# Two-layer transformer block with convolution, two attentions, FFN and gated output

A Trainium2 kernel in raw Bass, and a series of changes to it. Each change is traced through the code, then its result is given.

The kernel runs one sequence of 1024 tokens through normalisation, convolution, sliding-window attention, a second attention with a forget bias, an FFN and a gated output, with features on the partitions. The sync engine streams 201 weight units into `raw`, and gpsimd splits each into a rounded part `whi` and a remainder `wlo` over two slots. The tensor engine forms each product from three matmuls (`whi`·hi, `whi`·lo, `wlo`·hi) into the two halves `bank[0]` and `bank[1]`, while the scalar and vector engines evacuate them and split the next operands the same way. Dependencies are carried by counting semaphores: `tile_done` and `tile_out` for the banks, `w_hi` and `w_lo` for weights, and one set per norm and per attention. Many loops are `Fori` loops whose counters enter the wait values, and small Python loops are unrolled inside them.

## The inputs

The reference program's inputs, by name, type and shape:

~~~text
x: float32 [1, 1024, 1024]
norm_g: float32 [1, 1024]
w_in: float32 [1, 1024, 8704]
conv_w: float32 [1, 3, 1024]
q_norm_g: float32 [1, 64]
k_norm_g: float32 [1, 64]
sinks: float32 [1, 16]
w_conv_out: float32 [1, 1024, 1024]
w_attn_out: float32 [1, 1024, 1024]
gate_b: float32 [1, 2048]
w_out: float32 [1, 1024, 1024]
p_2: float32 [1, 1, 1024, 256]
attn_w_in_2: float32 [1, 1024, 3088]
attn_b_f_2: float32 [1, 16]
attn_w_out_2: float32 [1, 1024, 1024]
ssm_w_in_2: float32 [0, 1024, 6176]
ssm_conv_w_2: float32 [0, 4, 4096]
ssm_conv_b_2: float32 [0, 4096]
ssm_dt_bias_2: float32 [0, 32]
ssm_A_log_2: float32 [0, 32]
ssm_D_2: float32 [0, 32]
ssm_norm_w_2: float32 [0, 2048]
ssm_w_out_2: float32 [0, 2048, 1024]
ln_mix_g_2: float32 [1, 1024]
ln_mix_b_2: float32 [1, 1024]
ffn_w_up_2: float32 [1, 1024, 5632]
ffn_conv_w_2: float32 [1, 3, 2816]
ffn_conv_b_2: float32 [1, 2816]
ffn_w_down_2: float32 [1, 2816, 1024]
ln_ffn_g_2: float32 [1, 1024]
ln_ffn_b_2: float32 [1, 1024]
ple_w_proj_2: float32 [1, 256, 1024]
ple_w_gate_2: float32 [1, 1024, 1024]
ple_b_gate_2: float32 [1, 1024]
~~~

## The kernel

This version passes the check below. Parts that the changes do not touch are left out, as marked.

~~~python
from contextlib import ExitStack
from types import SimpleNamespace
import numpy as np
import concourse.bass as bass
import concourse.mybir as mybir
F32 = mybir.dt.float32
F32R = mybir.dt.float32r
ALU = mybir.AluOpType
ACT = mybir.ActivationFunctionType
AX = mybir.AxisListType.X
P = 128
D = 1024
S = 1024
KT = D // P
HALF = 512
DH = 64
NPAIR = 8
NB = S // P
FFN = 2816
FT = FFN // P
NGRP = FT // 2
PLE_KT = 2
NEG = -1e30
SCALE = DH ** -0.5
ALPHA = 2.0 ** 0.25
RMS_EPS, LN_EPS = 1e-6, 1e-5
U_CONV = 0
U_MIX = U_CONV + 4 * KT
U_SWA = U_MIX + 2 * KT
SWA_KV = 2 + 4 * 3
U_AOUT = U_SWA + 2 * SWA_KV
U_OUT = U_AOUT + KT
U_F = U_OUT + KT
U_FOX = U_F + 1
U_FOUT = U_FOX + 3 * NPAIR
U_FFN = U_FOUT + KT
U_PLE = U_FFN + 6 * NGRP
U_GATE = U_PLE + 2
U_END = U_GATE + KT
T_FFN = U_FFN
T_PLE = T_FFN + 12 * NGRP
T_GATE = T_PLE + KT
T_END = T_GATE + KT
C_NORM = 0
C_CONV = C_NORM + KT
C_QG = C_CONV + 3 * KT
C_KG = C_QG + 1
C_GATEB = C_KG + 1
C_FCW = C_GATEB + 2 * KT
C_FCB = C_FCW + 3 * FT
C_LN1G = C_FCB + FT
C_LN1B = C_LN1G + KT
C_LN2G = C_LN1B + KT
C_LN2B = C_LN2G + KT
C_PLEB = C_LN2B + KT
C_BF = C_PLEB + KT
C_SINK = C_BF + 1
N_COLS = C_SINK + 2 * NPAIR
def attention_plan(window):
    steps, chunks, ends = [], [], []
    for hh in range(2):
        for qb in range(NB):
            k0 = max(0, qb - 1) * P if window else 0
            w = (qb + 1) * P - k0
            s = len(steps)
            steps.append((hh, qb, k0, w))
            for c in range(0, w, HALF):
                chunks.append((s, c, min(HALF, w - c), c == 0, c + HALF >= w))
            ends.append(len(chunks))
    return steps, chunks, ends
def build(nc, xT, weights, cols, pT, out, t_scr, g_scr, c_scr):
    ctx = ExitStack()
    with ctx:
        top = [0]
        base = -(-nc.sbuf_base // 32) * 32
        def fixed(name, shape, dt):
            n = int(np.prod(shape[1:])) * 4
            t = nc.alloc_sbuf_tensor_at(name, [P, *shape[1:]], dt, offset=base + top[0])
            top[0] += -(-n // 32) * 32
            return t
# ... lines 81 to 105 left out
        def overlay(at, *specs):
            top[0] = at
            made = [fixed(*x) for x in specs]
            assert top[0] <= total, (top[0], total)
            return made
# ... lines 111 to 138 left out
        def psum(name, n):
            return ctx.enter_context(nc.psum_tensor(name, [P, n], F32))
        bank = [psum(f"bank{h}", HALF) for h in range(2)]
        score = [psum(f"score{s}", S) for s in range(2)]
        flip = psum("flip", HALF)
        pv = psum("pv", HALF)
        def sem(name):
            return ctx.enter_context(nc.semaphore(name))
        cols_in = sem("cols_in")
        const_made = sem("const_made")
        raw_in = [sem(f"raw_in{b}") for b in range(2)]
        w_hi = sem("w_hi")
        w_lo = sem("w_lo")
        tile_done = [sem(f"tile_done{h}") for h in range(2)]
        tile_out = [sem(f"tile_out{h}") for h in range(2)]
        def norm_sems(n):
            return SimpleNamespace(**{k: sem(f"{n}_{k}") for k in (
                "x_in", "acc", "mean", "centred", "sq", "sq_used", "std", "rstd", "y", "yb", "hi", "lo")})
        def att_sems(n):
            return SimpleNamespace(**{k: sem(f"{n}_{k}") for k in (
                "scored", "max", "neg_max", "exp", "sink", "total", "inv", "prob", "flipped", "hi", "lo", "pv",
                "fold", "o", "og", "o_hi", "o_lo", "q_raw", "q_sq", "q_ms", "q_std", "q_rstd", "q_n", "q_hi", "q_lo",
                "v_flip", "v_hi", "v_lo", "g_out", "c_in")})
        n0, n1, n2 = norm_sems("n0"), norm_sems("n1"), norm_sems("n2")
        sw, fx = att_sems("sw"), att_sems("fx")
        conv_step = sem("conv_step")
        conv_o = sem("conv_o")
        conv_hi = sem("conv_hi")
        conv_lo = sem("conv_lo")
        mix_done = sem("mix_done")
        t_stored = sem("t_stored")
        mt_in = [sem(f"mt_in{s}") for s in range(2)]
        mg_in = [sem(f"mg_in{s}") for s in range(2)]
        m_sum = sem("m_sum")
        m_hi = sem("m_hi")
        m_lo = sem("m_lo")
        x_in = [sem(f"x_in_{s}") for s in range(2)]
        x_hi = sem("x_hi")
        x_lo = sem("x_lo")
        f_step = sem("f_step")
        c_stored = sem("c_stored")
        z_part = sem("z_part")
        ffn_pad = sem("ffn_pad")
        up_conv = sem("up_conv")
        up_gelu = sem("up_gelu")
        up_prod = sem("up_prod")
        up_hi = sem("up_hi")
        up_lo = sem("up_lo")
        z_alpha = sem("z_alpha")
        p_in = sem("p_in")
        ple_hi = sem("ple_hi")
        ple_lo = sem("ple_lo")
        g_done = sem("g_done")
        g_sum = sem("g_sum")
        out_stored = sem("out_stored")
        passed = sem("passed")
        def settler(engine):
            def settle():
                engine.sem_inc(passed, 1)
            return settle
        block = ctx.enter_context(nc.Block())
        def hs(h):
            return slice(h * HALF, (h + 1) * HALF)
        def col(c):
            return cst[:, bass.ds(c, 1)] if not isinstance(c, int) else cst[:, c:c + 1]
        s_steps, s_chunks, s_ends = attention_plan(True)
        f_steps, f_chunks, f_ends = attention_plan(False)
        NST, NGR = len(s_steps), 4
        NCS, NCF = len(s_chunks), len(f_chunks)
        @block.sync
        def _(sp):
            for b in range(2):
                sp.dma_start(raw[b][:], weights[0, :, hs(b)]).then_inc(raw_in[b], 16)
            with sp.Fori(1, U_END) as u:
                for b in range(2):
                    sp.wait_ge(w_lo, u * 2 + (b - 1))
                    sp.dma_start(raw[b][:], weights[u, :, hs(b)]).then_inc(raw_in[b], 16)
        @block.gpsimd
        def _(pool):
            nc.gpsimd.memset(ident[:], 0.0).then_inc(const_made, 1)
            nc.gpsimd.memset(mask_f[:], 0.0).then_inc(const_made, 1)
            nc.gpsimd.memset(head_mean[:], 0.0).then_inc(const_made, 1)
            nc.gpsimd.memset(feat_mean[:], 1.0 / D).then_inc(const_made, 1)
            pool.wait_ge(const_made, 4)
            nc.gpsimd.affine_select(out=ident[:], in_=ident[:], compare_op=ALU.not_equal, fill=1.0, base=0,
                                    pattern=[[-1, P]], channel_multiplier=1).then_inc(const_made, 1)
            nc.gpsimd.affine_select(out=mask_f[:, 0:P], in_=mask_f[:, 0:P], compare_op=ALU.is_gt, fill=NEG, base=0,
                                    pattern=[[1, P]], channel_multiplier=-1).then_inc(const_made, 1)
            nc.gpsimd.affine_select(out=mask_f[:, P:2 * P], in_=mask_f[:, P:2 * P], compare_op=ALU.is_ge, fill=NEG,
                                    base=0, pattern=[[-1, P]], channel_multiplier=1).then_inc(const_made, 1)
            pool.wait_ge(const_made, 7)
            for h in range(2):
                nc.gpsimd.memset(head_mean[h * DH:(h + 1) * DH, h * DH:(h + 1) * DH], 1.0 / DH).then_inc(const_made, 1)
            pool.wait_ge(const_made, 9)
            nc.gpsimd.tensor_scalar(ident_r[:], ident[:], 1.0, 1.0, ALU.mult, ALU.mult).then_inc(const_made, 1)
            nc.gpsimd.tensor_scalar(mask_r[:], mask_f[:], 1.0, 1.0, ALU.mult, ALU.mult).then_inc(const_made, 1)
            nc.gpsimd.memset(eps_rms[:], RMS_EPS).then_inc(const_made, 1)
            nc.gpsimd.memset(eps_ln[:], LN_EPS).then_inc(const_made, 1)
            settle = settler(pool)
            def split(u, slot, freed):
                for b in range(2):
                    if freed is not None and b == 0:
                        pool.wait_ge(tile_done[1], freed)
                    pool.wait_ge(raw_in[b], u * 16 + 16)
                    settle()
                    hi, lo = whi[slot][:, 4 * b:4 * b + 4, :], wlo[slot][:, 4 * b:4 * b + 4, :]
                    src = raw[b][:].rearrange("p (k c) -> p k c", c=P)
                    nc.gpsimd.tensor_scalar(hi, src, 1.0, 1.0, ALU.mult, ALU.mult).then_inc(w_hi, 1)
                    pool.wait_ge(w_hi, u * 2 + (b + 1))
                    nc.gpsimd.tensor_tensor(lo, src, hi.bitcast(F32), ALU.subtract).then_inc(w_lo, 1)
            split(0, 0, None)
            split(1, 1, None)
            assert (U_FFN + 4 - 2) % 2 == 1
            with pool.Fori(0, (U_FFN + 4 - 3) // 2) as it:
                for c in range(2):
                    split(it * 2 + (2 + c), c, it * 2 + (1 + c))
            u = U_FFN + 3
            split(u, u % 2, u - 1)
            freed = (-1, 0, 1, 2, 3, 4)
            with pool.Fori(0, NGRP - 1) as it:
                for c in range(6):
                    split(it * 6 + (U_FFN + 4 + c), (U_FFN + c) % 2, it * 12 + (T_FFN + 4 + freed[c]))
            t = T_FFN + 4 + 12 * (NGRP - 1)
            for c, freed in enumerate((t - 4, t, t + 4, t + 8)):
                u = U_FFN + 4 + 6 * (NGRP - 1) + c
                split(u, u % 2, freed)
            for c in range(KT):
                u = U_GATE + c
                split(u, u % 2, (T_PLE + 4, T_PLE + 8)[c] if c < 2 else T_GATE + c - 1)
        @block.tensor
        def _(pe):
            def product(psum_ap, w, hi, lo, kts, wk, h):
                n = len(kts)
                for i, (kt, k) in enumerate(zip(kts, wk)):
                    for j, (ws, a) in enumerate(((whi, hi), (whi, lo), (wlo, hi))):
                        last = nc.tensor.matmul(psum_ap, ws[w][:, k, :], a[:, kt, hs(h)],
                                                start=(i == 0 and j == 0), stop=(i == n - 1 and j == 2))
                return last
            def tile(u, t, slot, hi, lo):
                pe.wait_ge(w_lo, u * 2 + 2)
                for h in range(2):
                    pe.wait_ge(tile_out[h], t)
                    product(bank[h][:], slot, hi, lo, range(KT), range(KT), h).then_inc(tile_done[h], 1)
            def quarter_tiles(u, t, slot, hi, lo, kts):
                pe.wait_ge(w_lo, u * 2 + 2)
                for m in range(4):
                    for h in range(2):
                        pe.wait_ge(tile_out[h], t + m)
                        product(bank[h][:], slot, hi, lo, kts, (2 * m, 2 * m + 1), h).then_inc(tile_done[h], 1)
            def norm(ns, mean):
                if mean:
                    for h in range(2):
                        if h == 0:
                            pe.wait_ge(ns.acc, 2 * KT)
                        nc.tensor.matmul(score[0][:, hs(h)], feat_mean[:], acc[:, hs(h)],
                                         start=True, stop=True).then_inc(ns.mean, 1)
                for j in range(KT):
                    pe.wait_ge(ns.sq, j + 1)
                    for h in range(2):
                        last = nc.tensor.matmul(score[1][:, hs(h)], feat_mean[:], sq[j % 2][:, hs(h)],
                                                start=(j == 0), stop=(j == KT - 1))
                    last.then_inc(ns.sq_used, 1)
            def head_norm(at, n):
                for h in range(2):
                    pe.wait_ge(at.q_sq, n * 2 + (h + 1))
                    nc.tensor.matmul(score[0][:, hs(h)], head_mean[:], s_sq[:, hs(h)],
                                     start=True, stop=True).then_inc(at.q_ms, 1)
            def flip_v(at, src, n, seen, ready):
                for h in range(2):
                    pe.wait_ge(tile_out[h], ready)
                    if h == 0:
                        pe.wait_ge(at.lo, n)
                    else:
                        pe.wait_ge(at.v_lo, seen)
                    for b in range(4):
                        last = nc.tensor.transpose(flip[:, b * P:(b + 1) * P],
                                                   src[:, (4 * h + b) * P:(4 * h + b + 1) * P], ident[:])
                    last.then_inc(at.v_flip, 1)
# ... lines 317 to 377 left out
            for kv in range(2):
# ... lines 379 to 384 left out
                with pe.Fori(0, 2) as it:
                    for pp in range(2):
# ... lines 387 to 392 left out
                        tile(it * 6 + (u + 2), it * 6 + (u + 2), u % 2, a_hi, a_lo)
                        pe.wait_ge(sw.q_lo, it * 2 + (n + 1))
                        attention(sw, (s_steps, s_chunks, s_ends), sq_hi, sq_lo, sk_hi, sk_lo, sv, (sp0, sp1),
                                  (sph0, sph1), (spl0, spl1), it * (2 * NST) + pair * NST,
                                  it * (2 * NCS) + pair * NCS, it * (2 * NGR) + pair * NGR)
            pe.wait_ge(sw.o_lo, NPAIR)
            with pe.Fori(0, KT // 2) as j:
                for c in range(2):
                    tile(j * 2 + (U_AOUT + c), j * 2 + (U_AOUT + c), (U_AOUT + c) % 2, b_hi, b_lo)
            pe.wait_ge(m_lo, 2 * KT)
            with pe.Fori(0, KT // 2) as j:
                for c in range(2):
                    tile(j * 2 + (U_OUT + c), j * 2 + (U_OUT + c), (U_OUT + c) % 2, a_hi, a_lo)
            pe.wait_ge(x_lo, 2 * KT)
            tile(U_F, U_F, U_F % 2, b_hi, b_lo)
            with pe.Fori(0, NPAIR // 2) as it:
                for pp in range(2):
# ... lines 410 to 412 left out
                    flip_v(fx, f_o, it * (2 * NCF) + pp * NCF, it * 4 + (2 * pp + 1), it * 6 + (u + 3))
                    pe.wait_ge(fx.v_lo, it * 4 + (2 * pp + 2))
                    attention(fx, (f_steps, f_chunks, f_ends), fq_hi, fq_lo, fk_hi, fk_lo, fv, (fp0, fp1),
                              (fph0, fph1), (fpl0, fpl1), it * (2 * NST) + pp * NST,
                              it * (2 * NCF) + pp * NCF, it * (2 * NGR) + pp * NGR)
            pe.wait_ge(fx.o_lo, NPAIR)
            with pe.Fori(0, KT // 2) as j:
                for c in range(2):
                    tile(j * 2 + (U_FOUT + c), j * 2 + (U_FOUT + c), (U_FOUT + c) % 2, a_hi, a_lo)
            norm(n1, True)
            pe.wait_ge(n1.lo, KT)
            def up(u, t):
                for c in range(4):
                    tile(u + c, t + c, (U_FFN + c) % 2, b_hi, b_lo)
            def down(u, t, group_parity, seen):
                pe.wait_ge(up_lo, seen)
                for q in range(2):
                    quarter_tiles(u + q, t + 4 * q, (U_FFN + q) % 2, a_hi, a_lo, (2 * group_parity, 2 * group_parity + 1))
            up(U_FFN, T_FFN)
            with pe.Fori(0, (NGRP - 1) // 2) as it:
                for g in range(2):
                    u, t = U_FFN + 4 + 6 * g, T_FFN + 4 + 12 * g
                    up(it * 12 + u, it * 24 + t)
                    down(it * 12 + (u + 4), it * 24 + (t + 4), g, it * 8 + 4 * (g + 1))
            down(U_PLE - 2, T_PLE - 8, (NGRP - 1) % 2, 4 * NGRP)
            pe.wait_ge(ple_lo, PLE_KT)
            for q in range(2):
                quarter_tiles(U_PLE + q, T_PLE + 4 * q, (U_PLE + q) % 2, p_hi, p_lo, range(PLE_KT))
            norm(n2, True)
            pe.wait_ge(n2.lo, KT)
            for j in range(KT):
                tile(U_GATE + j, T_GATE + j, (U_GATE + j) % 2, a_hi, a_lo)
        @block.scalar
        def _(act):
            settle = settler(act)
            act.dma_start(cst[:], cols).then_inc(cols_in, 16)
            for j in range(KT):
                act.dma_start(z[:, j, :], xT[j, :, :]).then_inc(n0.x_in, 16)
            def norm(ns, mean, hi, bias):
                for j in range(KT):
                    if mean:
                        act.wait_ge(ns.centred, j + 1)
                    elif j == 0:
                        act.wait_ge(ns.x_in, 16 * KT)
                    if j >= 2:
                        act.wait_ge(ns.sq_used, j - 1)
                    nc.scalar.activation(sq[j % 2][:], z[:, j, :], ACT.Square).then_inc(ns.sq, 1)
                act.wait_ge(ns.sq_used, KT)
                act.wait_ge(cols_in, 16)
                act.wait_ge(const_made, 13)
                nc.scalar.activation(nrm[:], score[1][:], ACT.Sqrt, bias=eps_ln[:] if mean else eps_rms[:]).then_inc(ns.std, 1)
                for j in range(KT):
                    act.wait_ge(ns.y, j + 1)
                    if bias is not None:
                        nc.scalar.activation(z[:, j, :], z[:, j, :], ACT.Identity, bias=col(bias + j)).then_inc(ns.yb, 1)
                        act.wait_ge(ns.yb, j + 1)
                    nc.scalar.activation(hi[:, j, :], z[:, j, :], ACT.Copy).then_inc(ns.hi, 1)
            def copy_tile(dst, t):
                for h in range(2):
                    act.wait_ge(tile_done[h], t + 1)
                    nc.scalar.activation(dst[:, hs(h)], bank[h][:], ACT.Copy).then_inc(tile_out[h], 1)
            def v_hi(at, v, n):
                for h in range(2):
                    act.wait_ge(at.v_flip, n + (h + 1))
                    nc.scalar.activation(v[:, 4 * h:4 * h + 4, :, 0:DH],
                                         flip[:].rearrange("p (b h d) -> p b h d", h=2, d=DH), ACT.Copy).then_inc(at.v_hi, 1)
            def attention(at, plan, prob, pt_hi, fold, st, ch, gr, pair):
                steps, chunks, ends = plan
                def expo(s):
                    hh, qb, k0, w = steps[s]
                    act.wait_ge(at.flipped, ch + (ends[s - 2] if s >= 2 else 0))
                    act.wait_ge(at.neg_max, st + (s + 1))
                    src = score[s % 2] if at is sw else prob[s % 2]
                    nc.scalar.activation(prob[s % 2][:, 0:w], src[:, 0:w], ACT.Exp, bias=neg_max[:, s % 2:s % 2 + 1],
                                         scale=SCALE if at is sw else 1.0,
                                         accum_out=row_sum[:, s % 2:s % 2 + 1]).then_inc(at.exp, 1)
                    if at is sw:
                        settle()
                        nc.scalar.activation(sink_exp[:, s % 2:s % 2 + 1], neg_max[:, s % 2:s % 2 + 1], ACT.Exp,
                                             bias=col(pair * 2 + (C_SINK + hh))).then_inc(at.sink, 1)
                def normalise(s):
                    w = steps[s][3]
                    act.wait_ge(at.inv, st + (s + 1))
                    nc.scalar.activation(prob[s % 2][:, 0:w], prob[s % 2][:, 0:w], ACT.Copy,
                                         scale=row_inv[:, s % 2:s % 2 + 1]).then_inc(at.prob, 1)
                def high(n):
                    s, c, w, first, last = chunks[n]
                    if n >= 2:
                        act.wait_ge(at.pv, ch + (n - 1))
                    act.wait_ge(at.flipped, ch + (n + 1))
                    nc.scalar.activation(pt_hi[n % 2][:, 0:w], flip[:, 0:w], ACT.Copy).then_inc(at.hi, 1)
                expo(0)
# ... lines 505 to 519 left out
            def head_norm(at, n, dst_hi):
                for h in range(2):
                    act.wait_ge(at.q_ms, n * 2 + (h + 1))
                    nc.scalar.activation(s_sq[:, hs(h)], score[0][:, hs(h)], ACT.Sqrt, bias=eps_rms[:]).then_inc(at.q_std, 1)
                act.wait_ge(at.q_n, n + 1)
                nc.scalar.activation(dst_hi[:], s_raw[:], ACT.Copy).then_inc(at.q_hi, 1)
            def raw_and_square(at, t, n):
                for h in range(2):
                    act.wait_ge(tile_done[h], t + 1)
                    nc.scalar.activation(s_raw[:, hs(h)], bank[h][:], ACT.Copy).then_inc(tile_out[h], 1)
                for h in range(2):
                    act.wait_ge(tile_out[h], t + 1)
                    nc.scalar.activation(s_sq[:, hs(h)], s_raw[:, hs(h)], ACT.Square).then_inc(at.q_sq, 1)
# ... lines 533 to 596 left out
            def merged_hi(j):
                for h in range(2):
                    act.wait_ge(m_sum, j * 2 + (h + 1))
                    settle()
                    nc.scalar.activation(a_hi[:, j, hs(h)], m_m[:, hs(h)], ACT.Copy).then_inc(m_hi, 1)
# ... lines 602 to 611 left out
            def layer_hi(j):
                for h in range(2):
                    act.wait_ge(tile_out[h], j + (U_OUT + 1))
                    settle()
                    nc.scalar.activation(b_hi[:, j, hs(h)], x_sum[:, hs(h)], ACT.Copy).then_inc(x_hi, 1)
# ... lines 617 to 637 left out
            with act.Fori(0, NPAIR // 2) as it:
                for pp in range(2):
# ... lines 640 to 643 left out
                    for c, dst in enumerate((fq_hi, fk_hi)):
                        for h in range(2):
                            act.wait_ge(tile_done[h], it * 6 + (u + c + 1))
                            nc.scalar.activation(dst[:, hs(h)], bank[h][:], ACT.Copy).then_inc(fx.q_hi, 1)
                    act.wait_ge(fx.o_lo, it * 2 + pp)
                    copy_tile(f_o, it * 6 + (u + 2))
                    v_hi(fx, fv, it * 4 + 2 * pp)
                    attention(fx, (f_steps, f_chunks, f_ends), (fp0, fp1), (fph0, fph1), f_fold,
                              it * (2 * NST) + pp * NST, it * (2 * NCF) + pp * NCF, it * (2 * NGR) + pp * NGR, None)
                    act.wait_ge(fx.o, it * (2 * NGR) + (pp + 1) * NGR)
                    settle()
                    nc.scalar.activation(a_hi[:, it * 2 + pp, :], f_o[:], ACT.Copy).then_inc(fx.o_hi, 1)
            norm(n1, True, b_hi, C_LN1B)
            act.wait_ge(n1.lo, KT)
            for j in range(KT):
                nc.scalar.activation(z[:, j, :], z[:, j, :], ACT.Copy, scale=ALPHA).then_inc(z_alpha, 1)
# ... lines 660 to 683 left out
            for m in range(KT):
                copy_tile(ple[:, m, :], T_PLE + m)
            norm(n2, True, a_hi, C_LN2B)
            for j in range(KT):
                for h in range(2):
                    if j:
                        act.wait_ge(g_done, 2 * j - 1 + h)
                    act.wait_ge(tile_done[h], T_GATE + j + 1)
                    nc.scalar.activation(g_sig[:, hs(h)], bank[h][:], ACT.Sigmoid, bias=col(C_PLEB + j)).then_inc(tile_out[h], 1)
                act.wait_ge(g_sum, 2 * j + 2)
                act.dma_start(out[j, :, :], g_out[:]).then_inc(out_stored, 16)
            act.wait_ge(out_stored, 16 * KT)
        @block.vector
        def _(dve):
            v = nc.vector
            settle = settler(dve)
            def norm(ns, mean, hi, lo, gain):
                if mean:
                    dve.wait_ge(ns.mean, 2)
                    for j in range(KT):
                        v.tensor_tensor(z[:, j, :], z[:, j, :], score[0][:], ALU.subtract).then_inc(ns.centred, 1)
                dve.wait_ge(ns.std, 1)
                v.reciprocal(nrm[:], nrm[:]).then_inc(ns.rstd, 1)
                dve.wait_ge(ns.rstd, 1)
                def scaled(j):
                    if mean:
                        dve.wait_ge(ns.sq, j + 1)
                    v.scalar_tensor_tensor(z[:, j, :], z[:, j, :], col(gain + j), nrm[:], ALU.mult, ALU.mult).then_inc(ns.y, 1)
                scaled(0)
                for j in range(KT):
                    if j + 1 < KT:
                        scaled(j + 1)
                    dve.wait_ge(ns.hi, j + 1)
                    v.tensor_tensor(lo[:, j, :], z[:, j, :], hi[:, j, :].bitcast(F32), ALU.subtract).then_inc(ns.lo, 1)
            def v_lo(at, dst, n):
                for h in range(2):
                    dve.wait_ge(at.v_hi, n + (h + 1))
                    v.tensor_tensor(dst[:, 4 * h:4 * h + 4, :, DH:P], flip[:].rearrange("p (b h d) -> p b h d", h=2, d=DH),
                                    dst[:, 4 * h:4 * h + 4, :, 0:DH].bitcast(F32), ALU.subtract).then_inc(at.v_lo, 1)
            def attention(at, plan, prob, pt_hi, pt_lo, fold, o, bias, st, ch, gr, pair):
                steps, chunks, ends = plan
                def maxima(s):
                    hh, qb, k0, w = steps[s]
                    one = slice(s % 2, s % 2 + 1)
                    if at is sw:
                        dve.wait_ge(at.scored, st + (s + 1))
                        v.reduce_max(mx[:, one], score[s % 2][:, 0:w], AX).then_inc(at.max, 1)
                        dve.wait_ge(at.max, st + (s + 1))
                        v.tensor_scalar(neg_max[:, one], mx[:, one], -SCALE, neg_sink[:, bass.ds(pair * 2 + hh, 1)],
                                        ALU.mult, ALU.min).then_inc(at.neg_max, 1)
                    else:
                        dve.wait_ge(at.flipped, ch + (ends[s - 2] if s >= 2 else 0))
                        dve.wait_ge(at.scored, st + (s + 1))
                        settle()
                        v.tensor_tensor_reduce(out=prob[s % 2][:, 0:w], in0=score[s % 2][:, 0:w], in1=bias[hh][:, 0:w],
                                               scale=SCALE, scalar=-3.0e38, op0=ALU.subtract, op1=ALU.max,
                                               accum_out=mx[:, one]).then_inc(at.max, 1)
                        dve.wait_ge(at.max, st + (s + 1))
                        v.tensor_scalar(neg_max[:, one], mx[:, one], -1.0, None, ALU.mult).then_inc(at.neg_max, 1)
                def inverse(s):
                    one = slice(s % 2, s % 2 + 1)
                    if at is sw:
                        dve.wait_ge(at.sink, st + (s + 1))
                        v.tensor_tensor(row_sum[:, one], row_sum[:, one], sink_exp[:, one], ALU.add).then_inc(at.total, 1)
                        dve.wait_ge(at.total, st + (s + 1))
                    else:
                        dve.wait_ge(at.exp, st + (s + 1))
                    v.reciprocal(row_inv[:, one], row_sum[:, one]).then_inc(at.inv, 1)
                def low(n):
                    s, c, w, first, last = chunks[n]
                    dve.wait_ge(at.hi, ch + (n + 1))
                    v.tensor_tensor(pt_lo[n % 2][:, 0:w], flip[:, 0:w], pt_hi[n % 2][:, 0:w].bitcast(F32),
                                    ALU.subtract).then_inc(at.lo, 1)
# ... lines 757 to 773 left out
            def head_norm(at, n, gain, hi, lo):
                for h in range(2):
                    dve.wait_ge(at.q_std, n * 2 + (h + 1))
                    v.reciprocal(s_sq[:, hs(h)], s_sq[:, hs(h)]).then_inc(at.q_rstd, 1)
                dve.wait_ge(at.q_rstd, n * 2 + 2)
                v.scalar_tensor_tensor(s_raw[:], s_raw[:], col(gain), s_sq[:], ALU.mult, ALU.mult).then_inc(at.q_n, 1)
                dve.wait_ge(at.q_hi, n + 1)
                v.tensor_tensor(lo[:], s_raw[:], hi[:].bitcast(F32), ALU.subtract).then_inc(at.q_lo, 1)
# ... lines 782 to 815 left out
            for kv in range(2):
                head_norm(sw, 5 * kv, C_KG, sk_hi, sk_lo)
                v_lo(sw, sv, 2 * kv)
                with dve.Fori(0, 2) as it:
                    for pp in range(2):
# ... lines 821 to 824 left out
                        attention(sw, (s_steps, s_chunks, s_ends), (sp0, sp1), (sph0, sph1), (spl0, spl1), s_fold, s_o,
                                  None, it * (2 * NST) + pair * NST, it * (2 * NCS) + pair * NCS,
                                  it * (2 * NGR) + pair * NGR, it * 2 + pair)
                        dve.wait_ge(sw.o, it * (2 * NGR) + (pair + 1) * NGR)
                        for h in range(2):
                            dve.wait_ge(tile_out[h], it * 6 + (u + 2))
                        v.tensor_tensor(s_o[:], s_o[:], s_z[:], ALU.mult).then_inc(sw.og, 1)
                        dve.wait_ge(sw.o_hi, it * 2 + (pair + 1))
                        v.tensor_tensor(b_lo[:, it * 2 + pair, :], s_o[:], b_hi[:, it * 2 + pair, :].bitcast(F32),
                                        ALU.subtract).then_inc(sw.o_lo, 1)
            m_t, m_g = (m_t0, m_t1), (m_g0, m_g1)
            with dve.Fori(0, KT // 2) as it:
                for c in range(2):
                    dve.wait_ge(mg_in[c], it * 16 + 16)
                    dve.wait_ge(mt_in[c], it * 16 + 16)
                    dve.wait_ge(m_lo, it * 4 + 2 * c)
                    for h in range(2):
                        dve.wait_ge(tile_done[h], it * 2 + (U_AOUT + c + 1))
                        v.tensor_tensor(m_m[:, hs(h)], bank[h][:], m_g[c][:, hs(h)], ALU.mult).then_inc(tile_out[h], 1)
                    for h in range(2):
                        dve.wait_ge(tile_out[h], it * 2 + (U_AOUT + c + 1))
                        v.tensor_tensor(m_m[:, hs(h)], m_m[:, hs(h)], m_t[c][:, hs(h)], ALU.add).then_inc(m_sum, 1)
                    for h in range(2):
                        dve.wait_ge(m_hi, it * 4 + (2 * c + h + 1))
                        v.tensor_tensor(a_lo[:, it * 2 + c, hs(h)], m_m[:, hs(h)], a_hi[:, it * 2 + c, hs(h)].bitcast(F32),
                                        ALU.subtract).then_inc(m_lo, 1)
            x_ins = (x_in0, x_in1)
            with dve.Fori(0, KT // 2) as it:
                for c in range(2):
                    dve.wait_ge(x_in[c], it * 16 + 16)
                    dve.wait_ge(x_lo, it * 4 + 2 * c)
                    for h in range(2):
                        dve.wait_ge(tile_done[h], it * 2 + (U_OUT + c + 1))
                        v.tensor_tensor(x_sum[:, hs(h)], bank[h][:], x_ins[c][:, hs(h)], ALU.add).then_inc(tile_out[h], 1)
                    for h in range(2):
                        dve.wait_ge(x_hi, it * 4 + (2 * c + h + 1))
                        v.tensor_tensor(b_lo[:, it * 2 + c, hs(h)], x_sum[:, hs(h)], b_hi[:, it * 2 + c, hs(h)].bitcast(F32),
                                        ALU.subtract).then_inc(x_lo, 1)
            dve.wait_ge(f_step, 3)
            v.tensor_scalar(fp0[0:16, :], fp0[0:16, :], 0.0, None, ALU.min).then_inc(f_step, 1)
            dve.wait_ge(f_step, 4)
            v.tensor_tensor_scan(fp0[0:16, :], fp0[0:16, :], fp1[0:16, :], 0.0, ALU.add, ALU.subtract).then_inc(f_step, 1)
            dve.wait_ge(f_step, 5)
            v.tensor_scalar(fp1[0:16, :], fp0[0:16, :], 1.0 / SCALE, None, ALU.mult).then_inc(f_step, 1)
            dve.wait_ge(c_stored, 16)
            with dve.Fori(0, NPAIR // 2) as it:
                for pp in range(2):
                    u = U_FOX + 3 * pp
                    for c, (hi, lo) in enumerate(((fq_hi, fq_lo), (fk_hi, fk_lo))):
                        for h in range(2):
                            dve.wait_ge(fx.q_hi, it * 8 + (4 * pp + 2 * c + h + 1))
                            v.tensor_tensor(lo[:, hs(h)], bank[h][:], hi[:, hs(h)].bitcast(F32),
                                            ALU.subtract).then_inc(tile_out[h], 1)
                    for h in range(2):
                        dve.wait_ge(tile_out[h], it * 6 + (u + 2))
                    v_lo(fx, fv, it * 4 + 2 * pp)
                    dve.wait_ge(fx.c_in, it * 64 + (32 * pp + 32))
                    attention(fx, (f_steps, f_chunks, f_ends), (fp0, fp1), (fph0, fph1), (fpl0, fpl1), f_fold, f_o,
                              (fc0, fc1), it * (2 * NST) + pp * NST, it * (2 * NCF) + pp * NCF,
                              it * (2 * NGR) + pp * NGR, None)
                    dve.wait_ge(fx.o_hi, it * 2 + (pp + 1))
                    v.tensor_tensor(a_lo[:, it * 2 + pp, :], f_o[:], a_hi[:, it * 2 + pp, :].bitcast(F32),
                                    ALU.subtract).then_inc(fx.o_lo, 1)
            dve.wait_ge(fx.o_lo, NPAIR)
            v.memset(acc[:], 0.0).then_inc(z_part, 1)
            with dve.Fori(0, KT) as j:
                for h in range(2):
# ... lines 892 to 898 left out
                for h in range(2):
                    dve.wait_ge(z_part, j * 2 + (h + 2))
                    v.tensor_tensor(acc[:, hs(h)], acc[:, hs(h)], z[:, j, hs(h)], ALU.add).then_inc(n1.acc, 1)
                dve.wait_ge(n1.acc, j * 2 + 2)
            norm(n1, True, b_hi, b_lo, C_LN1G)
            def up(t, n, parity):
# ... lines 905 to 958 left out
def lay_out(a):
    a = {k: np.asarray(v) for k, v in a.items()}
    def units(w):
        n = w.shape[1] // P
        return w.reshape(KT, P, n, P).transpose(2, 1, 0, 3).reshape(n, P, KT * P)
    def quarters(w):
        return w.reshape(2, P, 2, 4, P).transpose(2, 1, 3, 0, 4).reshape(2, P, KT * P)
# ... lines 966 to 1000 left out
    def columns(vec):
        return vec.reshape(-1, P).T
    def taps(w):
        return w.reshape(3, -1, P).transpose(2, 1, 0).reshape(P, -1)
    cols = np.concatenate([
        columns(a["norm_g"][0]), taps(a["conv_w"][0]), columns(np.tile(a["q_norm_g"][0], 2)),
        columns(np.tile(a["k_norm_g"][0], 2)), columns(a["gate_b"][0]), taps(a["ffn_conv_w_2"][0]),
        columns(a["ffn_conv_b_2"][0]), columns(a["ln_mix_g_2"][0]), columns(a["ln_mix_b_2"][0]),
        columns(a["ln_ffn_g_2"][0]), columns(a["ln_ffn_b_2"][0]), columns(a["ple_b_gate_2"][0]),
        columns(np.pad(a["attn_b_f_2"][0], (0, P - 2 * NPAIR))), np.tile(a["sinks"][0][order], (P, 1))], axis=1)
    assert cols.shape == (P, N_COLS)
    def feature_major(x):
        return np.ascontiguousarray(x.T.reshape(-1, P, S))
    return {"in_x": feature_major(a["x"][0]), "in_w": weights, "in_cols": np.ascontiguousarray(cols),
            "in_p": feature_major(a["p_2"][0, 0])}
def kernel(**inputs):
    import concourse.bacc as _bacc
    from concourse import mybir as _mybir
    from concourse.bass_utils import run_bass_kernel_spmd as _run
    arrays = lay_out(inputs)
    nc = _bacc.Bacc("TRN2", target_bir_lowering=False, num_devices=1)
    f32 = _mybir.dt.float32
    ins = {k: nc.dram_tensor(k, a.shape, f32, kind="ExternalInput").ap() for k, a in arrays.items()}
    out = nc.dram_tensor("out_y", (KT, P, S), f32, kind="ExternalOutput").ap()
    t_scr = nc.dram_tensor("t_scr", (KT, P, S), f32, kind="Internal").ap()
    g_scr = nc.dram_tensor("g_scr", (KT, P, S), f32, kind="Internal").ap()
    c_scr = nc.dram_tensor("c_scr", (2 * NPAIR, S), f32, kind="Internal").ap()
    build(nc, ins["in_x"], ins["in_w"], ins["in_cols"], ins["in_p"], out, t_scr, g_scr, c_scr)
    r = _run(nc, [arrays], core_ids=[0])
    return np.ascontiguousarray(r.results[0]["out_y"].reshape(D, S).T).reshape(1, S, D)
~~~

## The check

Each version is built for the chip and then run in the instruction-level simulator with its race detector on. The run must end, and the outputs must be finite and agree with the reference within bounds. A version can fail by a data race (a PSUM bank conflict among them), a semaphore race, a deadlock, NaN or inf, wrong values, a read of memory that it has not written, or a refusal by the build. The simulator fills memory that was never written with NaN and refuses most reads of bytes that still belong to an earlier tile.

## Change 1, to the kernel above

~~~diff
--- before.py
+++ after.py
@@ -191,11 +191,6 @@
         g_done = sem("g_done")
         g_sum = sem("g_sum")
         out_stored = sem("out_stored")
-        passed = sem("passed")
-        def settler(engine):
-            def settle():
-                engine.sem_inc(passed, 1)
-            return settle
         block = ctx.enter_context(nc.Block())
         def hs(h):
             return slice(h * HALF, (h + 1) * HALF)
@@ -234,13 +229,12 @@
             nc.gpsimd.tensor_scalar(mask_r[:], mask_f[:], 1.0, 1.0, ALU.mult, ALU.mult).then_inc(const_made, 1)
             nc.gpsimd.memset(eps_rms[:], RMS_EPS).then_inc(const_made, 1)
             nc.gpsimd.memset(eps_ln[:], LN_EPS).then_inc(const_made, 1)
-            settle = settler(pool)
             def split(u, slot, freed):
                 for b in range(2):
                     if freed is not None and b == 0:
                         pool.wait_ge(tile_done[1], freed)
                     pool.wait_ge(raw_in[b], u * 16 + 16)
-                    settle()
+                    pool.wait_ge(const_made, 9)
                     hi, lo = whi[slot][:, 4 * b:4 * b + 4, :], wlo[slot][:, 4 * b:4 * b + 4, :]
                     src = raw[b][:].rearrange("p (k c) -> p k c", c=P)
                     nc.gpsimd.tensor_scalar(hi, src, 1.0, 1.0, ALU.mult, ALU.mult).then_inc(w_hi, 1)
@@ -444,7 +438,8 @@
                 tile(U_GATE + j, T_GATE + j, (U_GATE + j) % 2, a_hi, a_lo)
         @block.scalar
         def _(act):
-            settle = settler(act)
+            def settle():
+                act.wait_ge(const_made, 4)
             act.dma_start(cst[:], cols).then_inc(cols_in, 16)
             for j in range(KT):
                 act.dma_start(z[:, j, :], xT[j, :, :]).then_inc(n0.x_in, 16)
@@ -696,7 +691,8 @@
         @block.vector
         def _(dve):
             v = nc.vector
-            settle = settler(dve)
+            def settle():
+                dve.wait_ge(const_made, 4)
             def norm(ns, mean, hi, lo, gain):
                 if mean:
                     dve.wait_ge(ns.mean, 2)
~~~

This change removes the `passed` semaphore and turns each `settle()` into a wait on `const_made`, at 9 in `split` and at 4 on the scalar and vector engines. Two things are to be checked: whether the waits on `tile_done[1]` and `raw_in[b]` still hold back the writes to `whi` and `wlo`, and whether the waits ahead of each scalar or vector `settle()` still hold back the instruction after it.

Thirteen gpsimd instructions increment `const_made`: four memsets, three `affine_select` calls, two `head_mean` blocks, two rounding copies and two epsilon memsets. The gpsimd stream passes `pool.wait_ge(const_made, 9)` before it first calls `split`, so the same wait inside `split` is already met. `pool.wait_ge(tile_done[1], freed)` and `pool.wait_ge(raw_in[b], u * 16 + 16)` keep their places ahead of it. Unit 2, for example, rewrites slot 0 with `freed` equal to 1, after tile 0 has used that slot. The write to `wlo` still follows `pool.wait_ge(w_hi, u * 2 + (b + 1))`. Both slots stay protected.

On the scalar engine `merged_hi` waits for `m_sum`, `layer_hi` for `tile_out[h]`, and the copy of `f_o` for `fx.o`. On the vector engine `maxima` waits for `at.flipped` and `at.scored`. Each of these lines still precedes `settle()`. In `expo` the sink activation reads `neg_max`, whose wait precedes the first activation. The value 4 comes from memsets that wait for nothing, so the added waits close no circle.

Verdict: it passes the check.

Result: the version passed the check.

## Change 2, to the kernel above

~~~diff
--- before.py
+++ after.py
@@ -852,7 +852,6 @@
             with dve.Fori(0, KT // 2) as it:
                 for c in range(2):
                     dve.wait_ge(x_in[c], it * 16 + 16)
-                    dve.wait_ge(x_lo, it * 4 + 2 * c)
                     for h in range(2):
                         dve.wait_ge(tile_done[h], it * 2 + (U_OUT + c + 1))
                         v.tensor_tensor(x_sum[:, hs(h)], bank[h][:], x_ins[c][:, hs(h)], ALU.add).then_inc(tile_out[h], 1)
@@ -1026,5 +1025,6 @@
     g_scr = nc.dram_tensor("g_scr", (KT, P, S), f32, kind="Internal").ap()
     c_scr = nc.dram_tensor("c_scr", (2 * NPAIR, S), f32, kind="Internal").ap()
     build(nc, ins["in_x"], ins["in_w"], ins["in_cols"], ins["in_p"], out, t_scr, g_scr, c_scr)
+    nc.finalize()
     r = _run(nc, [arrays], core_ids=[0])
     return np.ascontiguousarray(r.results[0]["out_y"].reshape(D, S).T).reshape(1, S, D)
~~~

This change drops the vector engine's wait on `x_lo` ahead of the addition into `x_sum` and calls `nc.finalize()` between `build` and `_run`. Two things are to be checked: whether the reads of `x_sum` by `layer_hi` and by the `b_lo` subtraction are ordered before the next tile overwrites it, and whether `_run` accepts and runs an `nc` that has already been finalized.

For tile 0 the vector engine adds `bank[h][:]` and `x_in0` into `x_sum`, and `layer_hi` copies each half to `b_hi`. The vector engine then reads each half in the subtraction into `b_lo`, which increments `x_lo`. Passing `dve.wait_ge(x_hi, it * 4 + (2 * c + h + 1))` at 2 proves both scalar copies done, so `layer_hi` is safe.

The add of tile 1 into `x_sum[:, hs(0)]` then waits for `x_in[1]` at 16, a load into `x_in1`, and for `tile_done[0]` at 86. The tensor engine reaches 86 once `tile_out[0]` is 85, an increment by tile 0's add. The chain passes through no subtraction, so the write is unordered with the half-0 read, a data race; half 1 has the same gap afterwards. On a chip the FIFO vector queue runs the half-1 subtraction between the two; the detector does not count the queue's order for these two instructions.

`nc.finalize()` stands after `build`, which has emitted every engine's stream. Nothing in the printed code gives it a wait between these instructions.

Verdict: it fails with a data race.

Result: the version failed with a data race.

~~~text
RaceCondition: Single-core race (core 0)
WRITE(x_sum_111) without proper synchronization with prior op READ(x_sum_111) which is DVE instruction #906, but this WRITE is only synchronized with DVE instructions through #905.
Prior Instruction I-10313 : DVE TensorTensor out=[dt.float32r@b_lo_72_set:R[DVE_tmp_10320][[8192, 128], [1, 512]]] in=[dt.float32@x_sum_111_set:[[1024, 128], [1, 512]], dt.float32@b_hi_71_set:R[DVE_tmp_10318][[8192, 128], [1, 512]]] op=AluOpType.subtract  update:S[x_lo]++1
Current Instruction I-10338 : DVE TensorTensor wait:S[tile_done0]>=R[DVE_tmp_10335] out=[dt.float32@x_sum_111_set:[[1024, 128], [1, 512]]] in=[dt.float32@bank0_set:[[512, 128], [1, 512]], dt.float32@x_in1_110_set:[[1024, 128], [1, 512]]] op=AluOpType.add  update:S[tile_out0]++1
~~~

## Change 3, to the kernel above

~~~diff
--- before.py
+++ after.py
@@ -234,13 +234,12 @@
             nc.gpsimd.tensor_scalar(mask_r[:], mask_f[:], 1.0, 1.0, ALU.mult, ALU.mult).then_inc(const_made, 1)
             nc.gpsimd.memset(eps_rms[:], RMS_EPS).then_inc(const_made, 1)
             nc.gpsimd.memset(eps_ln[:], LN_EPS).then_inc(const_made, 1)
-            settle = settler(pool)
             def split(u, slot, freed):
                 for b in range(2):
                     if freed is not None and b == 0:
                         pool.wait_ge(tile_done[1], freed)
                     pool.wait_ge(raw_in[b], u * 16 + 16)
-                    settle()
+                    pool.wait_ge(const_made, 9)
                     hi, lo = whi[slot][:, 4 * b:4 * b + 4, :], wlo[slot][:, 4 * b:4 * b + 4, :]
                     src = raw[b][:].rearrange("p (k c) -> p k c", c=P)
                     nc.gpsimd.tensor_scalar(hi, src, 1.0, 1.0, ALU.mult, ALU.mult).then_inc(w_hi, 1)
~~~

This change replaces the `settle()` in the gpsimd function `split` with a wait for `const_made` at 9, leaving the scalar and vector engines' `settle()` on `passed`. Two things are to be checked: whether the write to `whi[slot]` still starts only after both `tile_done[1]` and `raw_in[b]` reach their values, and whether `const_made` has a value that lets every call of `split` proceed.

In `split` the lines `pool.wait_ge(tile_done[1], freed)` for `b == 0` and `pool.wait_ge(raw_in[b], u * 16 + 16)` stay ahead of the new wait, and the write to `hi` follows all three in one stream. Unit 2 rewrites slot 0 with `freed` 1, after tile 0. Unit 129 rewrites slot 1 with `freed` 128, after tile 127, whose weights sat there. The Trainium skill's TensorE page says matmuls complete in program order, so `tile_done[1]` at that count covers half 0 too. Half `b == 1` comes after these waits in the same stream. The write still starts after both.

`const_made` gets 4 increments from the first memsets, 3 from `affine_select`, 2 from `head_mean`, 2 from the rounding copies and 2 from the epsilon memsets, 13 in all. The stream passes its own `pool.wait_ge(const_made, 9)` before `split` is first called, and the count only rises. The calls cover units 0 to 200, two halves each, so 402 waits all find 9 already reached. `passed` is only incremented in the printed code, so fewer increments block nothing.

Verdict: it passes the check.

Result: the version passed the check.
